# A change to a kernel

A Trainium2 kernel in raw Bass. Each change is traced through the code before it is run; then its result is given, and at the end why.

## The inputs

From the reference program:

~~~python
D_MODEL = 1024
BATCH = 1
SEQ = 512
DEPTH = 1
GRID_W = 64
CTX_LEN = 256
MLA_HEADS = 8
QK_NOPE = 64
QK_ROPE = 32
QK_DIM = QK_NOPE + QK_ROPE
V_DIM = 64
Q_LORA = 384
KV_LORA = 256
ROPE_THETA = 10000.0
Q_BLOCK = 128
F_GROUPS = 4
F_GROUP_DIM = 128
D_F = F_GROUPS * F_GROUP_DIM
OFF_Q = 0
OFF_KV = OFF_Q + Q_LORA
OFF_KPE = OFF_KV + KV_LORA
OFF_F = OFF_KPE + QK_ROPE
OFF_GA = OFF_F + D_F
OFF_GB = OFF_GA + D_MODEL
N_IN = OFF_GB + D_MODEL
N_EXPERTS = 16
D_EXPERT = 512
CAPACITY_FACTOR = 2
EPS = 1e-6
LRU_HEADS = 16
LRU_HEAD_DIM = 64
D_LRU = LRU_HEADS * LRU_HEAD_DIM
SC_GROUPS = 8
SC_GROUP_DIM = 64
D_SC = SC_GROUPS * SC_GROUP_DIM
D_MIX = D_LRU + D_SC
D_IN = 2 * D_LRU + 3 * D_SC
LRU_CONV_WIDTH = 4
SC_CONV_WIDTH = 3
RG_C = 8.0
D_FF = 3 * D_MODEL
FFN_CONV_WIDTH = 3
_drawn_inputs = setup_inputs
def setup_inputs(seed=0):
    out = dict(first_inputs(seed))
    for name, value in second_inputs(seed + 1).items():
        if name != "x":
            out[name + "_2"] = value
    return out
def setup_inputs(seed=0):
    import zlib
    import numpy as np
    out = dict(_drawn_inputs(seed))
    spreads = {}
    factors = {'ctx': 5.746,
     'c_ctx': 4.001,
     'b_mod': 3.425,
     'norm1_g': 8.0,
     'q_a_norm_g': 8.0,
     'kv_a_norm_g': 8.0,
     'w_q_up': 3.367,
     'q_norm_g': 8.0,
     'k_norm_g': 8.0,
     'norm2_g': 7.982,
     'norm1_g_2': 3.651,
     'lru_ba_2': 64.0,
     'lru_bx_2': 64.0,
     'norm2_g_2': 22.408,
     'final_g_2': 7.484,
     'lru_conv_b_2': 8.0}
    for name, (base, spread) in spreads.items():
        noise = np.random.default_rng([zlib.crc32(name.encode()), seed]).standard_normal(out[name].shape)
        drawn = base * np.exp(spread * noise) if base else spread * noise
        out[name] = __import__('jax').numpy.asarray(drawn.astype(out[name].dtype))
    for name, factor in factors.items():
        out[name] = (out[name] * factor).astype(out[name].dtype)
    return out
~~~

## The kernel

This version passes the check below. Parts that the changes do not touch are left out, as marked.

~~~python
import concourse.bass as bass
from concourse import mybir
from contextlib import ExitStack
F32 = mybir.dt.float32
F32R = mybir.dt.float32r
I32 = mybir.dt.int32
ALU = mybir.AluOpType
ACT = mybir.ActivationFunctionType
AX = mybir.AxisListType
P = 128
T = 512
TC = 256
TK = T + TC
D = 1024
KD = D // P
EPS = 1e-6
H = 8
# ... lines 18 to 24 left out
TT = T // P
# ... lines 26 to 29 left out
PAIRS = NE // 2
LRU = 8
SC = 4
FF = 3072 // P
QUARTERS = 4
FQ = FF // QUARTERS
# ... lines 36 to 42 left out
B = 128
# ... lines 44 to 58 left out
        self.at = {}
    def add(self, *name):
        assert name not in self.at, name
        self.at[name] = len(self.at)
# ... lines 63 to 68 left out
        self.tiles = Order()
        self.bank, self.freed, self.prev = [], [], []
# ... lines 71 to 75 left out
    def phase(self, nb):
        self.nb, self.start = nb, len(self.tiles)
# ... lines 78 to 92 left out
    def freed_count(self, t):
        return self.freed[t][1]
def section_start(name, split_only):
    n = 0
    for s, k, split in SECTIONS:
# ... lines 98 to 103 left out
    for _, k, split in SECTIONS:
# ... lines 105 to 110 left out
SPLIT0 = {s: section_start(s, True) for s, _, sp in SECTIONS if sp}
RAW_N = {s: sum(k for _, k, _ in SECTIONS[:i]) for i, (s, _, _) in enumerate(SECTIONS)}
RAW0 = {s: section_start(s, False) for s, _, sp in SECTIONS}
LAST_SPLIT = SPLIT0["w_in_2"]
# ... lines 115 to 119 left out
def blocks(base, first, count, width=B):
    return range(base + first // CH, base + (first + count * width - 1) // CH + 1)
# ... lines 122 to 163 left out
SPLITS = split_steps()
# ... lines 165 to 172 stand in the diff
    for g in range(4):
# ... lines 174 to 249 left out
    def combine(i, j):
# ... lines 251 to 257 left out
    for i in range(PAIRS):
# ... lines 259 to 269 left out
        p.add("act_t", i, by=("act_t_done", i + 1), bank=2)
# ... lines 271 to 295 stand in the diff
    p.phase(5)
    for q in range(QUARTERS):
# ... lines 298 to 303 left out
PLAN = make_plan()
TILE = PLAN.tiles
LAST = PLAN.last_user
NSPLIT = len(RAW_OF_SPLIT)
def split_due(c):
    n = RAW_OF_SPLIT[c] - NRAW
# ... lines 310 to 316 stand in the diff
SPLIT_DUE = [split_due(c) for c in range(NSPLIT)]
FFN0 = TILE["ff_g", 0, 0]
FFN_TILES = 2 * FQ + KD
FFN_CHUNKS = 9
def build(nc, stream, cols_d, x_d, ctx_d, router_d, wab_d, rope_d, rot_d, dftc_d, ident_d, iota_d, out):
    with ExitStack() as ctx:
        base = 16512
        def at(name, kb, shape, dt=F32):
            return nc.alloc_sbuf_tensor_at(name, shape, dt, offset=base + int(kb * 1024))
        def sem(name):
            return ctx.enter_context(nc.semaphore(name))
# ... lines 328 to 331 left out
        R = 80
        x1 = at("x1", R + 96, [P, KD, T])
        cols = at("cols", R + 122.75, [P, NCOLS])
        mod = at("mod", R + 124.25, [P, 48, 2])
# ... lines 336 to 349 left out
        h_hi = at("h_hi", R + 0, [P, KD, T], F32R)
        h_lo = at("h_lo", R + 16, [P, KD, T], F32R)
# ... lines 352 to 401 left out
        m_hi = at("m_hi", R + 0, [P, KD, T], F32R)
# ... lines 403 to 408 stand in the diff
        h2t = at("h2t", R + 56, [P, TT, D])
# ... lines 410 to 418 left out
        slots = at("slots", R + 118, [NE, T])
# ... lines 420 to 425 left out
        aff_m = at("aff_m", R + 122.5625, [P, TT])
# ... lines 427 to 436 stand in the diff
        wab = at("wab", R + 112, [P, 2, LRU, P])
        ysc_hi = at("ysc_hi", R + 80, [P, SC, T], F32R)
        ysc_lo = at("ysc_lo", R + 88, [P, SC, T], F32R)
        sc_c = at("sc_c", R + 112, [P, T])
        sc_cx = at("sc_cx", R + 114, [P, T])
        sc_acc = at("sc_acc", R + 116, [P, T])
# ... lines 443 to 458 stand in the diff
        ex_used = sem("ex_used")
# ... lines 460 to 464 left out
        freed_act = sem("freed_act")
        freed_dve = sem("freed_dve")
        hi_done = sem("hi_done")
        lo_done = sem("lo_done")
# ... lines 469 to 473 left out
        modb_done = sem("modb_done")
# ... lines 475 to 480 left out
        sq_done = sem("sq_done")
        sq_summed = sem("sq_summed")
        pre_done = sem("pre_done")
# ... lines 484 to 490 left out
        resid_done = sem("resid_done")
# ... lines 492 to 494 left out
        bc_full = sem("bc_full")
# ... lines 496 to 504 left out
        silu_e = sem("silu_e")
        act_done = sem("act_done")
        act_t_done = sem("act_t_done")
        conv_done = sem("conv_done")
        a_sq_done = sem("a_sq_done")
# ... lines 510 to 517 left out
        sp_done = sem("sp_done")
# ... lines 519 to 528 stand in the diff
        def bank(*name):
            return psum[:, PLAN.bank[TILE[name]], :]
        def full(eng, *name):
            eng.wait_ge(tile_full, TILE[name] + 1)
        @block.sync
        def _(sp):
# ... lines 535 to 547 left out
            def refill(n):
                split, k = CHUNKS[n - NRAW]
# ... lines 550 to 562 left out
                    sp.wait_ge(tile_full, LAST["split", LAST_SPLIT - NHL + (m - NRAW) // 2] + 1)
# ... lines 564 to 573 left out
        def _(pool):
            nc.gpsimd.memset(ones[:], 1.0).then_inc(ones_done, 1)
            def lo(c, slot, raw_slot):
# ... lines 577 to 582 stand in the diff
# ... lines 583 to 610 left out
            def modulation_b():
# ... lines 612 to 614 left out
                def chunk(i, c):
                    slot = (n + c) % NRAW
                    pool.wait_ge(raw_full[slot], i * 16 + 16 * ((n + c) // NRAW + 1))
                    for m in range(2):
                        w = raw[:, slot, m * KD * B:(m + 1) * KD * B].rearrange("p (k c) -> p k c", k=KD)
                        ins = nc.gpsimd.tensor_tensor(w, w, x_cond, ALU.mult)
# ... lines 621 to 641 left out
        def _(pe):
            mm = nc.tensor.matmul
            seen = [0]
            def open_tile(*name):
                t = TILE[name]
                prev = PLAN.prev[t]
                if prev is not None:
                    pe.wait_ge(freeing[PLAN.freed[prev][0]], PLAN.freed_count(prev))
                return psum[:, PLAN.bank[t], :]
            def weights(base, off, width):
                c, o = base + off // CH, off % CH
                assert o + width <= CH
                if c + 1 > seen[0]:
                    pe.wait_ge(w_lo_done, c + 1)
                    seen[0] = c + 1
                return w_hi[:, c % NHL, o:o + width], w_lo[:, c % NHL, o:o + width]
            def mm3(o, w, x, start, stop):
                mm(o, w[0], x[0], start=start, stop=False)
                mm(o, w[0], x[1], start=False, stop=False)
                return mm(o, w[1], x[0], start=False, stop=stop)
            def done(ins):
                ins.then_inc(tile_full, 1)
            def project(o, base, off, width, ks, x_of):
                for i, k in enumerate(ks):
                    last = mm3(o, weights(base, off + i * width, width), x_of(k), i == 0, i == len(ks) - 1)
                return last
# ... lines 668 to 671 left out
                o = open_tile("mod", g)
# ... lines 673 to 691 left out
            def columns(o, at, src, tiles, rows=P, start=True, stop=True):
                for t in range(tiles):
                    last = mm(o[:, at + t:at + t + 1], src[:, t * P:(t + 1) * P], one[0:rows, :],
                              start=start and t == 0, stop=stop, skip_group_check=True)
                return last
            def broadcast(o, at, tiles, rows=P):
                for t in range(tiles):
                    last = mm(o[0:rows, t * P:(t + 1) * P], rcol[:, at + t:at + t + 1].to_broadcast([P, rows]), ident[:],
                              start=True, stop=True)
                return last
            rcols = [0]
            def wait_rcol():
                rcols[0] += 1
                pe.wait_ge(rcol_done, rcols[0])
# ... lines 706 to 715 left out
            o, o2 = open_tile("bc_x"), open_tile("bc_c")
            wait_rcol()
            done(broadcast(o, 0, TT))
            done(broadcast(o2, TT, 2))
# ... lines 720 to 732 stand in the diff
# ... lines 733 to 869 left out
            project_two((open_tile("attn_o", 0), open_tile("attn_o", 1)),
                        lambda i, k: weights(SPLIT0["wo"], (i * 4 + k) * B, B), att_x, SPLITS["attn", 0], 4)
# ... lines 872 to 884 stand in the diff
                        lambda i, k: weights(SPLIT0["w_out"], (i * 8 + k) * B, B), merged_x, SPLITS["m", 0])
# ... lines 886 to 893 stand in the diff
# ... lines 894 to 927 left out
                o = open_tile("gates", i)
# ... lines 929 to 938 left out
                o = open_tile("combine", i, j)
# ... lines 940 to 961 left out
            for i in range(PAIRS):
# ... lines 963 to 967 left out
                o = open_tile("gate_e", i)
# ... lines 969 to 993 left out
                for half in range(2):
                    o = open_tile("ye", i, half)
                    for c in range(2):
                        last = two_blocks(o, a_of, m0 + 8 + 2 * half + c, 2 * c, FE)
# ... lines 998 to 1006 stand in the diff
                    o = open_tile(name, j)
# ... lines 1008 to 1038 stand in the diff
                if t < 0:
                    pe.wait_ge(resid_done, q * KD + RES2 + t + KD + 1)
                elif t < 2 * FQ:
# ... lines 1042 to 1048 stand in the diff
                    if c + 1 > got[0]:
                        pe.wait_ge(w_lo_done, q * FFN_CHUNKS + ffc + c + 1)
                        got[0] = c + 1
# ... lines 1052 to 1058 stand in the diff
                        bank_free(q, t + 1)
                        for k in range(FQ):
                            pe.wait_ge(lo_done, q * FQ + SPLITS["ff", 0, k] + 1)
# ... lines 1062 to 1069 left out
                    bank_free(q, t)
# ... lines 1071 to 1088 stand in the diff
            nsplit = [0]
            def split_weights(t):
# ... lines 1091 to 1100 left out
            def take(*name):
                split_weights(TILE[name])
                full(act, *name)
                return bank(*name)
            def hi(dst, src, **kw):
                A(dst, src, ACT.Identity if "bias" in kw else ACT.Copy, **kw).then_inc(hi_done, 1)
            pres = [0]
            def hi_of_pre(dst, src, **kw):
                pres[0] += 1
                act.wait_ge(pre_done, pres[0])
                hi(dst, src, **kw)
# ... lines 1112 to 1210 left out
            for j in range(KD):
                split_weights(TILE["attn_o", j])
                if j >= 1:
# ... lines 1214 to 1228 stand in the diff
            for j in range(KD):
                act.wait_ge(h2_pre, j + 1)
                A(h2[:, j, :], h2[:, j, :], ACT.Identity, bias=mod[:, 3 * KD + j, 0:1]).then_inc(h2_done, 1)
# ... lines 1232 to 1248 left out
            for i in range(PAIRS):
# ... lines 1250 to 1252 left out
                A(gate_s[:], bank("gate_e", i), ACT.Silu).then_inc(silu_e, 1)
# ... lines 1254 to 1268 stand in the diff
                    act.wait_ge(lru_b_done, j)
                A(e_i[:], take("lru_i", j), ACT.Sigmoid, bias=col("lru_bx_2", j)).then_inc(freed_act, 1)
                act.wait_ge(freed_act, PLAN.freed_count(TILE["lru_r", j]))
                A(lru_v[:, j, :], lru_a[:, j, :], ACT.Tanh, scale=c8[:, j:j + 1]).then_inc(av_done, 1)
            def lru_decay():
                for j in range(LRU):
                    A(lru_a[:, j, :], lru_a[:, j, :], ACT.Exp, scale=nc8[:, j:j + 1]).then_inc(act_seq, 1)
                    act.wait_ge(act_seq, 4 + j + 1)
                    if j >= 2:
                        act.wait_ge(v_ready, j - 1)
                    A(a_sq[:, j % 2, :], lru_a[:, j, :], ACT.Square).then_inc(a_sq_done, 1)
                act.wait_ge(v_ready, LRU)
                for j in range(LRU):
                    A(lru_v[:, j, :], lru_v[:, j, :], ACT.Sqrt).then_inc(mult_done, 1)
            act.wait_ge(sp_done, 1)
# ... lines 1284 to 1302 stand in the diff
                hi(ysc_hi[:, j, :], sc_y[:])
# ... lines 1304 to 1324 stand in the diff
            assert pres[0] == pf
            for q in range(QUARTERS):
# ... lines 1327 to 1333 stand in the diff
                        A(acc[:, g % 2, :], o, ACT.Copy, scale=wcol).then_inc(acc_done, 1)
                    act.wait_ge(accg_done, g + 1)
                    A(ff_gl[:, g % 2, :], acc_g[:, g % 2, :], ACT.Gelu_apprx_tanh).then_inc(glu_done, 1)
                    act.wait_ge(pre_done, pf + g + 1)
                    if i == 0 and q >= 1:
                        full(act, "ff_o", q - 1, KD - 1)
# ... lines 1340 to 1346 stand in the diff
        @block.vector
        def _(dve):
            V = nc.vector
            n = [0]
            def link(ins):
                n[0] += 1
                ins.then_inc(dve_seq, 1)
                dve.wait_ge(dve_seq, n[0])
            def pre_(ins):
                ins.then_inc(pre_done, 1)
            def lo(dst, src, hi_part, *name):
                dve.wait_ge(hi_done, SPLITS[name] + 1)
                return V.tensor_tensor(dst, src, hi_part.bitcast(F32), ALU.subtract)
            def take(*name):
                full(dve, *name)
                return bank(*name)
            def free(ins):
                ins.then_inc(freed_dve, 1)
# ... lines 1365 to 1367 left out
                free(V.tensor_tensor(mod[:, 4 * g:4 * g + 4, :], take("mod", g)[:, 0:8].rearrange("p (m c) -> p m c", c=2),
                                     b, ALU.add))
# ... lines 1370 to 1393 left out
            def modulation_x(c):
                dve.wait_ge(raw_full[c % NRAW], 16 * (c // NRAW + 1))
                for k in range(KD):
# ... lines 1397 to 1399 left out
                    else:
                        ins = V.scalar_tensor_tensor(out=macc_x[:, c, :], in0=w, scalar=s, in1=macc_x[:, c, :],
# ... lines 1402 to 1421 left out
            def norm(count, pre_of, mk_pre, mk_lo):
                for j in range(count + 1):
                    if j < count:
                        pre_(mk_pre(j))
                    if j >= 1:
                        mk_lo(j - 1).then_inc(lo_done, 1)
            def mk0(src, a, r, w):
                def f(j):
                    if j >= 2:
                        dve.wait_ge(lo_done, SPLITS[w, j - 2] + 1)
                    elif w == "hc":
                        dve.wait_ge(lo_done, SPLITS["h", KD - 2 + j] + 1)
                    return V.scalar_tensor_tensor(out=pre[:, j % 2, 0:src.shape[2]], in0=src[:, j, :], scalar=a[:, j:j + 1],
                                                  in1=r, op0=ALU.mult, op1=ALU.mult)
                return f
            def lo0(dst, hi_t, i, w, width):
                def f(j):
                    dve.wait_ge(hi_done, SPLITS[w, j] + 1)
                    return V.scalar_tensor_tensor(out=dst[:, j, :], in0=pre[:, j % 2, 0:width], scalar=mod[:, j, i:i + 1],
                                                  in1=hi_t[:, j, :].bitcast(F32), op0=ALU.add, op1=ALU.subtract)
# ... lines 1442 to 1555 left out
            def residual(j, name, base, scale=None):
                o = take(*name)
                if scale is None:
                    ins = V.tensor_tensor(x1[:, j, :], o, x1[:, j, :], ALU.add)
                else:
                    ins = V.scalar_tensor_tensor(out=x1[:, j, :], in0=o, scalar=scale, in1=x1[:, j, :],
                                                 op0=ALU.mult, op1=ALU.add)
                ins.then_inc(resid_done, 1)
            nrms = [0]
            def inverse():
# ... lines 1566 to 1577 stand in the diff
            lg = take("logits")[:, 0:TT * NE].rearrange("p (t e) -> p t e", t=TT)
            link(V.tensor_reduce(aff_m[:], lg, AX.X, ALU.max))
            V.tensor_tensor(aff[:], lg, aff_m[:].unsqueeze(2).to_broadcast([P, TT, NE]), ALU.subtract).then_inc(logit_max, 1)
# ... lines 1581 to 1604 left out
            def combined(i, j):
                residual(j, ("combine", i, j), 0, mod[:, 5 * KD + j, 0:1])
# ... lines 1607 to 1617 left out
            for i in range(PAIRS):
# ... lines 1619 to 1637 left out
                for half in range(2):
                    dve.wait_ge(hi_done, SPLITS["ye", i, half] + 1)
                    w = slice(half * T, half * T + T)
# ... lines 1641 to 1661 stand in the diff
# ... lines 1662 to 1669 left out
# ... lines 1670 to 1677 stand in the diff
                u = conv_u[:, j % 3, :]
                tap = lambda k: col("lru_conv_w_2", k * LRU + j)
# ... lines 1680 to 1684 left out
                V.scalar_tensor_tensor(out=u[:, 3:T], in0=o[:, 0:T - 3], scalar=tap(0), in1=u[:, 3:T],
                                       op0=ALU.mult, op1=ALU.add).then_inc(conv_done, 1)
            def lru_gates(j):
                dve.wait_ge(freed_act, PLAN.freed_count(TILE["lru_i", j]))
                V.tensor_tensor(lru_b[:, j, :], e_i[:], conv_u[:, j % 3, :], ALU.mult).then_inc(lru_b_done, 1)
            def lru_decay(j):
                dve.wait_ge(a_sq_done, j + 1)
                V.scalar_tensor_tensor(out=lru_v[:, j, :], in0=a_sq[:, j % 2, :], scalar=1.0, in1=lru_v[:, j, :],
# ... lines 1693 to 1706 stand in the diff
                link(V.tensor_scalar(sc_acc[:], sc_cx[:], tap(2), None, ALU.mult))
                for k in (1, 0):
# ... lines 1709 to 1714 stand in the diff
                dve.wait_ge(lo_done, SPLITS["y_sc", j] + 1)
# ... lines 1716 to 1718 left out
            for j in range(LRU):
                dve.wait_ge(mult_done, j + 1)
                link(V.tensor_tensor(lru_b[:, j, :], lru_b[:, j, :], lru_v[:, j, :], ALU.mult))
# ... lines 1722 to 1739 stand in the diff
                    if i < FQ:
                        g = q * FQ + i
# ... lines 1742 to 1747 stand in the diff
# ... lines 1748 to 1757 left out
                    if i >= 1:
                        g = q * FQ + i - 1
# ... lines 1760 to 1766 stand in the diff
def kernel(**inputs):
# ... lines 1768 to 1772 left out
    def tiles(w, m=B):
# ... lines 1774 to 1784 left out
    norm = 1.0 / np.sqrt(T * P)
# ... lines 1786 to 1793 left out
        an = (pos.astype(f)[:, None] * inv[None, :]).astype(f)
        an = np.concatenate([an, an], axis=1).T
# ... lines 1796 to 1804 left out
    mod = tiles(w_mod)
# ... lines 1806 to 1828 left out
    w2 = a["w_in_2"][0]
# ... lines 1830 to 1879 left out
~~~

## The check

Each version is built for the chip and then run in the instruction-level simulator with its race detector on. The run must end, and the outputs must be finite and agree with the reference within bounds. A version can fail by a data race, a semaphore race, a deadlock, NaN or inf, wrong values, a read of memory that it has not written, or a refusal by the build. The simulator fills memory that was never written with NaN and refuses most reads of bytes that still belong to an earlier tile.

## Change 1, to the kernel above

~~~diff
--- before.py
+++ after.py
@@ -165,8 +165,10 @@
 GROUPS = PAIRS // 2
 RES2 = 2 * KD + PAIRS * KD
 PRE_Q = 2 * KD + QL + KL
-PRE_SC = PRE_Q + 2 * H + 2 * KD
-PRE_FF = PRE_SC + SC + LRU + KD
+PRE_SC = PRE_Q + 2 * H + KD
+PRE_FF = PRE_SC + SC + LRU
+GATES_AFTER = {3: (0,), 4: (1, 2), 5: (3,), 6: (4,), 7: (5,)}
+GATES_LAST = (6, 7)
 def make_plan():
     p = Plan()
     s1 = SPLIT0["s1"]
@@ -271,25 +273,27 @@
         xe(i, 1)
         for half in range(2):
             p.add("ye", i, half, by=("lo_done", SPLITS["ye", i, half] + 1), bank=3 + half)
-    p.phase(6)
     for j in range(KD):
-        p.add("combine", PAIRS - 1, j, by=("resid_done", RES2 - KD + j + 1))
+        p.add("combine", PAIRS - 1, j, by=("resid_done", RES2 - KD + j + 1), bank=(0, 1, 2, 5)[j % 4])
     w = SPLIT0["w_in_2"]
+    def lru_gates(i):
+        p.add("lru_r", i, by="act")
+        p.add("lru_i", i, by="act")
     for j in range(LRU):
-        p.add("lru_x", j, by=("conv_done", j + 1), split=blocks(w, j * 8 * B, 8))
-        if j >= 2:
-            p.add("lru_r", j - 2, by="act")
-            p.add("lru_i", j - 2, by="act")
+        if j == 2:
+            p.phase(6)
+        p.add("lru_x", j, by=("conv_done", j + 1), split=blocks(w, j * 8 * B, 8), bank=3 + j if j < 2 else None)
+        for i in GATES_AFTER.get(j, ()):
+            lru_gates(i)
     for j in range(SC):
-        p.add("sc_c", j, by="act", split=blocks(w, (LRU + 3 * j) * 8 * B, 8))
+        p.add("sc_c", j, split=blocks(w, (LRU + 3 * j) * 8 * B, 8))
         if j == 0:
-            for i in (LRU - 2, LRU - 1):
-                p.add("lru_r", i, by="act")
-                p.add("lru_i", i, by="act")
+            for i in GATES_LAST:
+                lru_gates(i)
         p.add("sc_x", j, split=blocks(w, (LRU + 3 * j + 1) * 8 * B, 8))
         p.add("sc_b", j, by=("pre_done", PRE_SC + j + 1), split=blocks(w, (LRU + 3 * j + 2) * 8 * B, 8))
     for j in range(LRU):
-        p.add("lru_gate", j, by="act", split=blocks(w, (LRU + 3 * SC + j) * 8 * B, 8))
+        p.add("lru_gate", j, by=("gl_in", j + 1), split=blocks(w, (LRU + 3 * SC + j) * 8 * B, 8))
     for j in range(KD):
         p.add("mix_o", j, by=("resid_done", RES2 + j + 1), split=blocks(SPLIT0["w_out_2"], j * 12 * B, 12))
     w = SPLIT0["ffn"]
@@ -310,7 +314,7 @@
     due = [LAST["split", c - NHL] + 1] if c >= NHL else [0]
     due += [LAST["raw", k] + 1 for sp, k in CHUNKS[:max(n + 1, 0)] if not sp]
     if c >= SPLIT0["w_in_2"]:
-        due.append(TILE["ye", PAIRS - 1, 1] + 1)
+        due.append(TILE["gate_e", PAIRS - 1] + 1)
     if SPLIT0["wo"] <= c < SPLIT0["w_in_2"]:
         due.append(TILE["sT", H - 1, 3 if c == SPLIT0["wo"] else 5])
     return max(due)
@@ -403,6 +407,7 @@
         m_lo = at("m_lo", R + 16, [P, KD, T], F32R)
         m_tmp = at("m_tmp", R + 42, [P, 2, T])
         sq = at("sq", R + 48, [P, 2, T])
+        sq_2 = at("sq_2", R + 48, [P, 4, T])
         h2 = at("h2", R + 80, [P, KD, T])
         h2t_hi = at("h2t_hi", R + 16, [P, TT, D], F32R)
         h2t_lo = at("h2t_lo", R + 32, [P, TT, D], F32R)
@@ -427,10 +432,11 @@
         aff_s = at("aff_s", R + 122.59375, [P, TT])
         top8 = at("top8", R + 122.625, [NE, 8])
         affs = at("affs", R + 116, [P, TT, 2 * NE], F32R)
-        lru_a = at("lru_a", R + 32, [P, LRU, T])
+        lru_a = at("lru_a", R + 0, [P, LRU, T])
         lru_v = at("lru_v", R + 48, [P, LRU, T])
         lru_b = at("lru_b", R + 64, [P, LRU, T])
-        g_pre = at("g_pre", R + 80, [P, 2, T])
+        b_hi = at("b_hi", R + 16, [P, KD, T], F32R)
+        b_lo = at("b_lo", R + 32, [P, KD, T], F32R)
         conv_u = at("conv_u", R + 84, [P, 3, T])
         e_i = at("e_i", R + 90, [P, T])
         a_sq = at("a_sq", R + 118, [P, 2, T])
@@ -443,16 +449,16 @@
         sc_y = at("sc_y", R + 94, [P, T])
         gl = at("gl", R + 112, [P, 2, T])
         y_pre = at("y_pre", R + 116, [P, 2, T])
-        ylru_hi = at("ylru_hi", R + 32, [P, LRU, T], F32R)
+        ylru_hi = at("ylru_hi", R + 0, [P, LRU, T], F32R)
         ylru_lo = at("ylru_lo", R + 64, [P, LRU, T], F32R)
-        ff_hi = at("ff_hi", R + 32, [P, FQ, T], F32R)
-        ff_lo = at("ff_lo", R + 44, [P, FQ, T], F32R)
-        acc_g = at("acc_g", R + 56, [P, 2, T])
-        acc_u = at("acc_u", R + 60, [P, 2, T])
-        ff_gl = at("ff_gl", R + 64, [P, 2, T])
-        ff_pre = at("ff_pre", R + 68, [P, 2, T])
-        sq_last = at("sq_last", R + 72, [P, 2, T])
-        y_out = at("y_out", R + 0, [P, KD, T])
+        ff_hi = at("ff_hi", R + 48, [P, FQ, T], F32R)
+        ff_lo = at("ff_lo", R + 60, [P, FQ, T], F32R)
+        acc_g = at("acc_g", R + 0, [P, 2, T])
+        acc_u = at("acc_u", R + 4, [P, 2, T])
+        ff_gl = at("ff_gl", R + 8, [P, 2, T])
+        ff_pre = at("ff_pre", R + 12, [P, 2, T])
+        sq_last = at("sq_last", R + 80, [P, 4, T])
+        y_out = at("y_out", R + 16, [P, KD, T])
         psum = nc.alloc_psum_tensor("psum", [P, 8, T], F32)
         raw_full = [sem(f"raw_full{i}") for i in range(NRAW)]
         ex_full = [sem(f"ex_full{i}") for i in range(NEX)]
@@ -519,10 +525,14 @@
         y_done = sem("y_done")
         out_done = sem("out_done")
         z_done = sem("z_done")
+        gl_in = sem("gl_in")
+        gl_done = sem("gl_done")
+        ffz_done = sem("ffz_done")
         freeing = {"act": freed_act, "dve": freed_dve, "lo_done": lo_done, "resid_done": resid_done,
                    "qk_raw": qk_raw, "logit_max": logit_max, "act_done": act_done, "conv_done": conv_done,
                    "pre_done": pre_done, "accg_done": accg_done, "accu_done": accu_done,
-                   "modb_done": modb_done, "silu_e": silu_e, "act_t_done": act_t_done}
+                   "modb_done": modb_done, "silu_e": silu_e, "act_t_done": act_t_done,
+                   "gl_in": gl_in}
         block = ctx.enter_context(nc.Block())
         def col(name, j=0, n=1):
             return cols[:, COLS[name] + j:COLS[name] + j + n]
@@ -577,6 +587,8 @@
                 pool.wait_ge(w_hi_done, c + 1)
                 if LAST_SPLIT <= c < LAST_SPLIT + NHL:
                     pool.wait_ge(ex_used, PAIRS * EX_CHUNKS - NEX + NRAW + 2 * (c - LAST_SPLIT) + 2)
+                if c == LAST_SPLIT + 2:
+                    pool.wait_ge(lo_done, SPLITS["g", KD - 1] + 1)
                 nc.gpsimd.tensor_tensor(w_lo[:, slot, :], raw[:, raw_slot, :], w_hi[:, slot, :].bitcast(F32),
                                         ALU.subtract).then_inc(w_lo_done, 1)
             def token_lo():
@@ -720,13 +732,15 @@
             s1 = SPLIT0["s1"]
             hx = lambda k: (h_hi[:, k, :], h_lo[:, k, :])
             hcx = lambda k: (hc_hi[:, k, :], hc_lo[:, k, :])
-            def project_two(o2, w_of, x_of, splits, tiles=KD):
+            def project_two(o2, w_of, x_of, splits, tiles=KD, behind=None):
                 for k in range(tiles):
                     pe.wait_ge(lo_done, (splits + k if isinstance(splits, int) else splits[k]) + 1)
                     for i in range(2):
                         last = mm3(o2[i], w_of(i, k), x_of(k), k == 0, k == tiles - 1)
                         if k == tiles - 1:
                             done(last)
+                    if behind is not None:
+                        behind(k)
             ks = range(KD)
             project_two((open_tile("cq", 0), open_tile("cq", 1)),
                         lambda i, k: weights(s1, S1_QKV + (i * KD + k) * B, B), hx, SPLITS["h", 0])
@@ -872,13 +886,13 @@
             for j in range(2, KD):
                 done(project(open_tile("attn_o", j), SPLIT0["wo"], j * 4 * B, B, range(4), att_x))
             nsums = [0]
-            def sum_squares(j, buf, first, last_one):
+            def sum_squares(j, buf, slots=2):
                 nsums[0] += 1
                 pe.wait_ge(sq_done, SQ0 + nsums[0])
-                columns(psum[:, 7, :], 0, buf[:, j % 2, :], TT, start=first, stop=last_one).then_inc(sq_summed, 1)
-                if last_one:
-                    wait_rcol()
-                    broadcast(psum[:, 6, :], 0, TT).then_inc(bc_full, 1)
+                columns(psum[:, 7, :], 0, buf[:, j % slots, :], TT, start=j == 0, stop=j == KD - 1).then_inc(sq_summed, 1)
+            def rstd_rows():
+                wait_rcol()
+                broadcast(psum[:, 6, :], 0, TT).then_inc(bc_full, 1)
             SQ0 = 2 + QL + 2 * KL
             merged_x = lambda k: (m_hi[:, k, :], m_lo[:, k, :])
             project_two((open_tile("merged", 0), open_tile("merged", 1)),
@@ -886,8 +900,9 @@
             for j in range(1, KD):
                 if j >= 2:
                     done(project(open_tile("merged", j), SPLIT0["w_out"], j * 8 * B, B, ks, merged_x))
-                sum_squares(j - 1, sq, j == 1, False)
-            sum_squares(KD - 1, sq, False, True)
+                sum_squares(j - 1, sq)
+            sum_squares(KD - 1, sq)
+            rstd_rows()
             o = open_tile("logits")
             for k in range(KD):
                 pe.wait_ge(h2_done, k + 1)
@@ -998,9 +1013,6 @@
                     done(last)
             for j in range(KD):
                 combine(PAIRS - 1, j, first=j == 0)
-                if j >= 1:
-                    sum_squares(j - 1, sq, j == 1, False)
-            sum_squares(KD - 1, sq, False, True)
             w2 = SPLIT0["w_in_2"]
             def gates(j):
                 for g, name in enumerate(("lru_r", "lru_i")):
@@ -1008,31 +1020,37 @@
                     if g == 0:
                         pe.wait_ge(conv_done, j + 1)
                     done(mm(o, wab[:, g, j, :], conv_u[:, j % 3, :], start=True, stop=True))
+            bx = lambda k: (b_hi[:, k, :], b_lo[:, k, :])
+            def sums_behind(k):
+                if k >= 1:
+                    sum_squares(k - 1, sq_2, 4)
             project_two((open_tile("lru_x", 0), open_tile("lru_x", 1)),
-                        lambda i, k: weights(w2, (i * KD + k) * B, B), hx, SPLITS["g", 0])
+                        lambda i, k: weights(w2, (i * KD + k) * B, B), bx, SPLITS["g", 0], behind=sums_behind)
+            sum_squares(KD - 1, sq_2, 4)
             for j in range(2, LRU):
-                done(project(open_tile("lru_x", j), w2, j * 8 * B, B, ks, hx))
+                done(project(open_tile("lru_x", j), w2, j * 8 * B, B, ks, bx))
                 if j == 2:
+                    rstd_rows()
+                if j == 3:
                     pe.wait_ge(wab_in, 16)
-                gates(j - 2)
+                for i in GATES_AFTER.get(j, ()):
+                    gates(i)
             for j in range(SC):
                 for i, name in enumerate(("sc_c", "sc_x", "sc_b")):
-                    done(project(open_tile(name, j), w2, (LRU + 3 * j + i) * 8 * B, B, ks, hx))
+                    done(project(open_tile(name, j), w2, (LRU + 3 * j + i) * 8 * B, B, ks, bx))
                     if i == 0 and j == 0:
-                        gates(LRU - 2)
-                        gates(LRU - 1)
+                        for g in GATES_LAST:
+                            gates(g)
             for j in range(LRU):
-                done(project(open_tile("lru_gate", j), w2, (LRU + 3 * SC + j) * 8 * B, B, ks, hx))
+                done(project(open_tile("lru_gate", j), w2, (LRU + 3 * SC + j) * 8 * B, B, ks, bx))
             mix_x = lambda k: (ysc_hi[:, k, :], ysc_lo[:, k, :]) if k < SC else \
                 (ylru_hi[:, k - SC, :], ylru_lo[:, k - SC, :])
             project_two((open_tile("mix_o", 0), open_tile("mix_o", 1)),
                         lambda i, k: weights(SPLIT0["w_out_2"], (i * 12 + k) * B, B), mix_x,
                         [SPLITS["y_sc", k] if k < SC else SPLITS["y_lru", k - SC] for k in range(SC + LRU)], SC + LRU)
-            for j in range(1, KD):
-                if j >= 2:
-                    done(project(open_tile("mix_o", j), SPLIT0["w_out_2"], j * 12 * B, B, range(12), mix_x))
-                sum_squares(j - 1, sq, j == 1, False)
-            sum_squares(KD - 1, sq, False, True)
+            for j in range(2, KD):
+                done(project(open_tile("mix_o", j), SPLIT0["w_out_2"], j * 12 * B, B, range(12), mix_x))
+                sum_squares(j - 2, sq_2, 4)
             ffc = SPLIT0["ffn"]
             def bank_free(q, t):
                 t -= 5
@@ -1042,7 +1060,7 @@
                     pe.wait_ge((accg_done, accu_done)[t % 2], q * FQ + t // 2 + 1)
                 else:
                     pe.wait_ge(resid_done, q * KD + RES2 + KD + t - 2 * FQ + 1)
-            def quarter(q):
+            def quarter(q, behind=lambda t: None):
                 got = [0]
                 def ww(off):
                     c, o = off // CH, off % CH
@@ -1052,7 +1070,8 @@
                     return w_hi[:, (ffc + c) % NHL, o:o + B], w_lo[:, (ffc + c) % NHL, o:o + B]
                 bank_free(q, 0)
                 bank_free(q, 1)
-                project_two((psum[:, 0, :], psum[:, 1, :]), lambda i, k: ww((i * KD + k) * B), hx, SPLITS["g2", 0])
+                project_two((psum[:, 0, :], psum[:, 1, :]), lambda i, k: ww((i * KD + k) * B), bx, SPLITS["g2", 0])
+                behind(1)
                 for t in range(2, FFN_TILES):
                     if t == 2 * FQ:
                         bank_free(q, t)
@@ -1071,18 +1090,30 @@
                     o = psum[:, t % 5, :]
                     if t < 2 * FQ:
                         for k in range(KD):
-                            last = mm3(o, ww((t * KD + k) * B), hx(k), k == 0, k == KD - 1)
+                            last = mm3(o, ww((t * KD + k) * B), bx(k), k == 0, k == KD - 1)
                     else:
                         j = t - 2 * FQ
                         for k in range(FQ):
                             last = mm3(o, ww((2 * FQ * KD + j * FQ + k) * B), (ff_hi[:, k, :], ff_lo[:, k, :]),
                                        k == 0, k == FQ - 1)
                     done(last)
-            with pe.Fori(0, QUARTERS - 1) as q:
+                    behind(t)
+            def norm_behind(t):
+                if t == 1:
+                    sum_squares(KD - 2, sq_2, 4)
+                    sum_squares(KD - 1, sq_2, 4)
+                if t == 2:
+                    rstd_rows()
+            def last_behind(t):
+                if t >= 2 * FQ + 2:
+                    sum_squares(t - 2 * FQ - 2, sq_last, 4)
+            quarter(0, norm_behind)
+            with pe.Fori(1, QUARTERS - 1) as q:
                 quarter(q)
-            quarter(QUARTERS - 1)
-            for j in range(KD):
-                sum_squares(j, sq_last, j == 0, j == KD - 1)
+            quarter(QUARTERS - 1, last_behind)
+            sum_squares(KD - 2, sq_last, 4)
+            sum_squares(KD - 1, sq_last, 4)
+            rstd_rows()
         @block.scalar
         def _(act):
             A = nc.scalar.activation
@@ -1214,15 +1245,17 @@
                     hi_of_pre(m_hi[:, j - 1, :], m_tmp[:, (j - 1) % 2, :])
             hi_of_pre(m_hi[:, KD - 1, :], m_tmp[:, (KD - 1) % 2, :])
             nsq = [0]
-            def residual_squares(names, buf, base):
+            def residual_squares(names, buf, base, slots=2, part=None):
                 for j in range(KD):
                     if names is not None:
                         split_weights(TILE[names + (j,)])
                     act.wait_ge(resid_done, base + j + 1)
-                    if nsq[0] >= 2:
-                        act.wait_ge(sq_summed, nsq[0] - 1)
+                    if part is not None:
+                        hi(b_hi[:, j, :], x1[:, j, :], scale=col(part, j))
+                    if j >= slots:
+                        act.wait_ge(sq_summed, nsq[0] - slots + 1)
                     nsq[0] += 1
-                    A(buf[:, j % 2, :], x1[:, j, :], ACT.Square).then_inc(sq_done, 1)
+                    A(buf[:, j % slots, :], x1[:, j, :], ACT.Square).then_inc(sq_done, 1)
                 if names is not None:
                     split_weights(TILE[names + (KD - 1,)] + 1)
             residual_squares(("merged",), sq, KD)
@@ -1254,15 +1287,14 @@
                 if i // 2 + 1 < GROUPS:
                     dispatched(i // 2 + 1, i % 2 * 2)
                     dispatched(i // 2 + 1, i % 2 * 2 + 1)
+                if i == PAIRS - 1:
+                    split_weights(TILE["ye", i, 0])
                 act.wait_ge(freed_dve, PLAN.freed_count(TILE["gates", i]))
                 for half in range(2):
                     full(act, "ye", i, half)
                     hi(ye_hi[:, i % 2, half * T:half * T + T], bank("ye", i, half), scale=gcol[:, i:i + 1])
-            split_weights(TILE["combine", PAIRS - 1, 0])
             act.dma_start(wab[:], wab_d).then_inc(wab_in, 16)
-            residual_squares(("combine", PAIRS - 1), sq, RES2 - KD)
-            for j in range(KD):
-                hi_of_pre(h_hi[:, j, :], g_pre[:, j % 2, :])
+            residual_squares(("combine", PAIRS - 1), sq_2, RES2 - KD, 4, "norm1_g_2")
             def lru_gates(j):
                 A(lru_a[:, j, :], take("lru_r", j), ACT.Sigmoid, bias=col("lru_ba_2", j)).then_inc(freed_act, 1)
                 if j >= 1:
@@ -1284,19 +1316,13 @@
             A(sp_z, sp_z, ACT.Exp, scale=-1.0).then_inc(act_seq, 1)
             for j in range(LRU):
                 split_weights(TILE["lru_x", j])
-                if j >= 2:
-                    lru_gates(j - 2)
+                for i in GATES_AFTER.get(j, ()):
+                    lru_gates(i)
             for j in range(SC):
-                o = take("sc_c", j)
-                if j >= 1:
-                    full(act, "sc_x", j - 1)
-                    act.wait_ge(freed_dve, PLAN.freed_count(TILE["sc_x", j - 1]))
-                else:
-                    full(act, "lru_i", LRU - 1)
-                A(sc_c[:], o, ACT.Copy).then_inc(freed_act, 1)
+                split_weights(TILE["sc_c", j])
                 if j == 0:
-                    lru_gates(LRU - 2)
-                    lru_gates(LRU - 1)
+                    for i in GATES_LAST:
+                        lru_gates(i)
                 split_weights(TILE["sc_x", j])
                 split_weights(TILE["sc_b", j])
                 act.wait_ge(pre_done, PRE_SC + j + 1)
@@ -1304,21 +1330,16 @@
                 if j == 0:
                     lru_decay()
             for j in range(LRU):
-                o = take("lru_gate", j)
-                if j >= 2:
-                    act.wait_ge(pre_done, PRE_SC + SC + j - 1)
-                else:
-                    act.wait_ge(lo_done, SPLITS["y_sc", SC - 1] + 1)
-                A(gl[:, j % 2, :], o, ACT.Gelu_apprx_tanh).then_inc(freed_act, 1)
+                split_weights(TILE["lru_gate", j])
+                act.wait_ge(gl_in, j + 1)
+                A(gl[:, j % 2, :], gl[:, j % 2, :], ACT.Gelu_apprx_tanh).then_inc(gl_done, 1)
                 if j >= 1:
                     act.wait_ge(pre_done, PRE_SC + SC + j)
                     hi(ylru_hi[:, j - 1, :], y_pre[:, (j - 1) % 2, :])
             act.wait_ge(pre_done, PRE_SC + SC + LRU)
             hi(ylru_hi[:, LRU - 1, :], y_pre[:, (LRU - 1) % 2, :])
             pres[0] = PRE_SC + SC + LRU
-            residual_squares(("mix_o",), sq, RES2)
-            for j in range(KD):
-                hi_of_pre(h_hi[:, j, :], ff_pre[:, j % 2, :])
+            residual_squares(("mix_o",), sq_2, RES2, 4, "norm2_g_2")
             nc.scalar.preload_act_table(ACT.Gelu_apprx_tanh)
             cw = COLS["ffn_conv_w_2"]
             pf = PRE_FF
@@ -1327,7 +1348,9 @@
                 for i in range(FQ):
                     g = q * FQ + i
                     for half, name, acc in ((0, "ff_g", acc_g), (1, "ff_u", acc_u)):
-                        o = take(name, q, i)
+                        split_weights(TILE[name, q, i])
+                        o = bank(name, q, i)
+                        act.wait_ge(ffz_done, 2 * g + half + 1)
                         wcol = cols[:, cw + half * 3 * FF + 2 * FF + g:cw + half * 3 * FF + 2 * FF + g + 1]
                         if g >= 2:
                             act.wait_ge(pre_done, pf + g - 1)
@@ -1340,7 +1363,7 @@
                     hi(ff_hi[:, i, :], ff_pre[:, g % 2, :])
                 for j in range(KD):
                     split_weights(TILE["ff_o", q, j])
-            residual_squares(None, sq_last, RES2 + 4 * KD)
+            residual_squares(None, sq_last, RES2 + 4 * KD, 4)
             for j in range(KD):
                 act.wait_ge(y_done, 1 + j)
                 act.dma_start(out[:, j, :], y_out[:, j, :]).then_inc(out_done, 16)
@@ -1566,12 +1589,24 @@
                 nrms[0] += 1
                 dve.wait_ge(sq_summed, nrms[0] * KD)
                 inverse_norms(psum[:, 7, :], TT, [(0, TT, 1.0 / D)], None)
+            def rstd_rows():
                 dve.wait_ge(bc_full, nrms[0])
                 return psum[:, 6, :]
+            def residual_parts(name, base, gain, part, scale_of):
+                for j in range(KD + 1):
+                    if j < KD:
+                        residual(j, name + (j,), base, scale_of(j))
+                    if j >= 1:
+                        k = j - 1
+                        dve.wait_ge(hi_done, SPLITS[part, k] + 1)
+                        V.scalar_tensor_tensor(out=b_lo[:, k, :], in0=x1[:, k, :], scalar=col(gain, k),
+                                               in1=b_hi[:, k, :].bitcast(F32), op0=ALU.mult, op1=ALU.subtract)\
+                            .then_inc(lo_done, 1)
             dve.wait_ge(x_again, 16)
             for j in range(KD):
                 residual(j, ("merged", j), KD, mod[:, 2 * KD + j, 0:1])
-            rstd = inverse()
+            inverse()
+            rstd = rstd_rows()
             for j in range(KD):
                 V.scalar_tensor_tensor(out=h2[:, j, :], in0=x1[:, j, :], scalar=a2[:, j:j + 1], in1=rstd,
                                        op0=ALU.mult, op1=ALU.mult).then_inc(h2_pre, 1)
@@ -1641,21 +1676,11 @@
                     V.scalar_tensor_tensor(out=ye_lo[:, i % 2, w], in0=bank("ye", i, half), scalar=gcol[:, i:i + 1],
                                            in1=ye_hi[:, i % 2, w].bitcast(F32), op0=ALU.mult, op1=ALU.subtract)\
                         .then_inc(lo_done, 1)
-            for j in range(KD):
-                combined(PAIRS - 1, j)
             lam = col("lru_lambda_2", 0, LRU)
             link(V.tensor_scalar(sp_s, lam, -1.0, None, ALU.mult))
             V.tensor_tensor(sp_z, lam, sp_s, ALU.max).then_inc(sp_done, 1)
-            rstd = inverse()
-            def gain(src, dst, g, name):
-                def f(j):
-                    if j >= 2:
-                        dve.wait_ge(lo_done, SPLITS[name, j - 2] + 1)
-                    return V.scalar_tensor_tensor(out=dst[:, j % 2, :], in0=src[:, j, :], scalar=col(g, j), in1=rstd,
-                                                  op0=ALU.mult, op1=ALU.mult)
-                return f
-            norm(KD, None, gain(x1, g_pre, "norm1_g_2", "g"),
-                 lambda j: lo(h_lo[:, j, :], g_pre[:, j % 2, :], h_hi[:, j, :], "g", j))
+            residual_parts(("combine", PAIRS - 1), RES2 - KD, "norm1_g_2", "g", lambda j: mod[:, 5 * KD + j, 0:1])
+            inverse()
             dve.wait_ge(act_seq, 4)
             link(V.tensor_scalar(sp_s2, sp_z, 2.0, None, ALU.add))
             link(V.reciprocal(sp_s2, sp_s2))
@@ -1670,8 +1695,10 @@
             link(V.scalar_tensor_tensor(out=sp_p, in0=sp_p, scalar=2.0, in1=sp_s, op0=ALU.mult, op1=ALU.add))
             link(V.tensor_scalar(c8, sp_p, 8.0, None, ALU.mult))
             link(V.tensor_scalar(nc8, sp_p, -8.0, None, ALU.mult))
+            rstd = rstd_rows()
             def lru_conv(j):
                 o = take("lru_x", j)
+                link(V.tensor_tensor(o, o, rstd, ALU.mult))
                 if j >= 3:
                     full(dve, "lru_i", j - 3)
                     dve.wait_ge(lru_b_done, j - 2)
@@ -1693,14 +1720,18 @@
                                        op0=ALU.add, op1=ALU.mult).then_inc(v_ready, 1)
             for j in range(LRU):
                 lru_conv(j)
-                if j >= 2:
-                    lru_gates(j - 2)
+                for i in GATES_AFTER.get(j, ()):
+                    lru_gates(i)
             for j in range(SC):
+                o = take("sc_c", j)
                 if j == 0:
-                    lru_gates(LRU - 2)
-                    lru_gates(LRU - 1)
+                    for i in GATES_LAST:
+                        lru_gates(i)
+                    full(dve, "lru_i", LRU - 1)
+                link(V.tensor_tensor(o, o, rstd, ALU.mult))
+                free(V.tensor_tensor(sc_c[:], o, rstd, ALU.mult))
+                dve.wait_ge(freed_dve, PLAN.freed_count(TILE["sc_c", j]))
                 o = take("sc_x", j)
-                dve.wait_ge(freed_act, PLAN.freed_count(TILE["sc_c", j]))
                 free(V.tensor_tensor(sc_cx[:], o, sc_c[:], ALU.mult))
                 dve.wait_ge(freed_dve, PLAN.freed_count(TILE["sc_x", j]))
                 tap = lambda k: col("sc_conv_w_2", k * SC + j)
@@ -1709,6 +1740,7 @@
                     s = 2 - k
                     link(V.scalar_tensor_tensor(out=sc_acc[:, s:T], in0=sc_cx[:, 0:T - s], scalar=tap(k),
                                                 in1=sc_acc[:, s:T], op0=ALU.mult, op1=ALU.add))
+                link(V.tensor_tensor(sc_acc[:], sc_acc[:], rstd, ALU.mult))
                 o = take("sc_b", j)
                 pre_(V.tensor_tensor(sc_y[:], o, sc_acc[:], ALU.mult))
                 lo(ysc_lo[:, j, :], sc_y[:], ysc_hi[:, j, :], "y_sc", j).then_inc(lo_done, 1)
@@ -1722,18 +1754,18 @@
                 link(V.tensor_tensor_scan(lru_v[:, j, :], lru_a[:, j, :], lru_b[:, j, :], 0.0, ALU.mult, ALU.add))
             for j in range(LRU + 1):
                 if j < LRU:
-                    dve.wait_ge(freed_act, PLAN.freed_count(TILE["lru_gate", j]))
-                    if j >= 2:
-                        dve.wait_ge(lo_done, SPLITS["y_lru", j - 2] + 1)
-                    pre_(V.tensor_tensor(y_pre[:, j % 2, :], lru_v[:, j, :], gl[:, j % 2, :], ALU.mult))
+                    o = take("lru_gate", j)
+                    V.tensor_tensor(gl[:, j % 2, :], o, rstd, ALU.mult).then_inc(gl_in, 1)
                 if j >= 1:
-                    lo(ylru_lo[:, j - 1, :], y_pre[:, (j - 1) % 2, :], ylru_hi[:, j - 1, :], "y_lru", j - 1)\
-                        .then_inc(lo_done, 1)
-            for j in range(KD):
-                residual(j, ("mix_o", j), RES2)
-            rstd = inverse()
-            norm(KD, None, gain(x1, ff_pre, "norm2_g_2", "g2"),
-                 lambda j: lo(h_lo[:, j, :], ff_pre[:, j % 2, :], h_hi[:, j, :], "g2", j))
+                    k = j - 1
+                    dve.wait_ge(gl_done, k + 1)
+                    if k >= 2:
+                        dve.wait_ge(lo_done, SPLITS["y_lru", k - 2] + 1)
+                    pre_(V.tensor_tensor(y_pre[:, k % 2, :], lru_v[:, k, :], gl[:, k % 2, :], ALU.mult))
+                    lo(ylru_lo[:, k, :], y_pre[:, k % 2, :], ylru_hi[:, k, :], "y_lru", k).then_inc(lo_done, 1)
+            residual_parts(("mix_o",), RES2, "norm2_g_2", "g2", lambda j: None)
+            inverse()
+            rstd = rstd_rows()
             cw = COLS["ffn_conv_w_2"]
             for q in range(QUARTERS):
                 for i in range(FQ + 1):
@@ -1742,6 +1774,7 @@
                         for half, name, acc in ((0, "ff_g", acc_g), (1, "ff_u", acc_u)):
                             tap = lambda k: cols[:, cw + half * 3 * FF + k * FF + g:cw + half * 3 * FF + k * FF + g + 1]
                             o = take(name, q, i)
+                            V.tensor_tensor(o, o, rstd, ALU.mult).then_inc(ffz_done, 1)
                             dve.wait_ge(acc_done, 2 * g + half + 1)
                             a = acc[:, g % 2, :]
                             link(V.scalar_tensor_tensor(out=a[:, 1:T], in0=o[:, 0:T - 1], scalar=tap(1), in1=a[:, 1:T],
@@ -1760,7 +1793,8 @@
                         lo(ff_lo[:, i - 1, :], ff_pre[:, g % 2, :], ff_hi[:, i - 1, :], "ff", q, i - 1).then_inc(lo_done, 1)
                 for j in range(KD):
                     residual(j, ("ff_o", q, j), RES2 + (1 + q) * KD)
-            rstd = inverse()
+            inverse()
+            rstd = rstd_rows()
             for j in range(KD):
                 V.scalar_tensor_tensor(out=y_out[:, j, :], in0=x1[:, j, :], scalar=col("final_g_2", j), in1=rstd,
                                        op0=ALU.mult, op1=ALU.mult).then_inc(y_done, 1)
~~~

### Trace

1. Hunks, in diff order.
- Constants: PRE_SC and PRE_FF each lose norm counts; GATES_AFTER and GATES_LAST are new.
- Plan: last combine tiles go to banks 0, 1, 2, 5; lru_x 0 and 1 to banks 3 and 4; `p.phase(6)` moves to lru_x 2; sc_c is freed by the default, lru_gate by gl_in.
- split_due: the w_in_2 bound becomes gate_e.
- Buffers: sq_2 R+48 (4 slots); lru_a and ylru_hi R+0; b_hi R+16; b_lo R+32; ff_hi R+48; ff_lo R+60; acc_g, acc_u, ff_gl, ff_pre R+0 to R+16; sq_last R+80; y_out R+16.
- Semaphores: gl_in, gl_done, ffz_done.
- Pool: one extra lo_done wait at LAST_SPLIT+2.
- PE: project_two gets `behind`; sum_squares and rstd_rows are split apart; sums run behind projections; the first and last quarters are unrolled.
- ACT: residual_squares writes b_hi; the gates are rescheduled; gelu works in place on gl.
- DVE: residual_parts writes b_lo; projections are multiplied by rstd afterwards.

2. Is PRE_SC right? The old g_pre norm did KD pre_done increments and is gone, so PRE_SC drops one KD. PRE_FF loses its further KD in the same way with the g2 norm. The assert `pres[0] == pf` compares PRE_SC+SC+LRU with PRE_FF: equal.

3. Do the sums and the four-slot buffer deadlock? ACT enters the combine norm with nsq = 8. At j=4 it waits sq_summed >= 8-4+1 = 5, then squares. That wait is low: the sum that read slot 0 of this norm is number 9. The code, however, increments nsq at each j, so at j=4 nsq is 12 before the increment and the wait is 9.

4. Correcting step 3: four squares have already raised nsq from 8 to 12, so the value is 12-4+1 = 9, the first sum of this norm. At j=7 it is 12, the fourth. PE issues sum 0 behind k=1, which needs lo_done for g 1 and ACT's square 0; at j ACT waits for sum j-4, behind k=j-3, so b parts 4 to 7 do not depend on it circularly. inverse waits 8, 16, 24, 32; PE gives eight per norm (mix: 0 to 5 in the loop, 6 and 7 in norm_behind). Consistent.

5. Is b_hi written over live h2t_hi (R+16) or b_lo over h2t_lo (R+32)? ACT writes b_hi 0 after `act.wait_ge(resid_done, base + j + 1)`, the first last-pair combine. PE issued that combine after all expert dispatches, and its matmuls complete in order. This is closed for those readers; other tenants lie in lines left out.

6. Later overlaps. ylru_hi at R+0 replaces lru_a: its first hi follows a pre_done issued after every scan. acc_g at R+0 is written after `act.wait_ge(ffz_done, 2 * g + half + 1)`, which follows the ff tile and hence PE's reads of ylru_hi. y_out at R+16 replaces b_hi: DVE writes after the last bc_full, behind all quarters. sq_last at R+80 follows the mix_o reads of ysc_hi.

7. Is the algebra right? g parts hold x1*gain without rstd. lru_x is multiplied once. For sc, c gets rstd twice, x none, the convolution result once, b none: three factors in all, as needed. lru_gate gets one, each ff projection one. The values agree.

8. gl slots: DVE writes gl 0, gl 1, then y_pre 0, then gl 2 into slot 0. The read of slot 0 for y_pre 0 precedes it on the queue, and ACT's gelu 0 is behind gl_done 1. For ACT's gelu this is closed by `dve.wait_ge(gl_done, k + 1)`; for DVE's own read, by the hi_done wait in `lo`, since ACT's hi of y_pre 0 waits for that product's pre_done.

9. Operand legality: `V.tensor_tensor(o, o, rstd, ALU.mult)` has o in a PSUM bank and rstd = `psum[:, 6, :]`. The Trainium skill's PSUM page says VectorE may take at most one tensor input from PSUM, and that the second is read as zeros with no error. The same holds for `free(V.tensor_tensor(sc_c[:], o, rstd, ...))` and for `V.tensor_tensor(gl[:, j % 2, :], o, rstd, ...)`. On the chip this is wrong. Whether the builder refuses it or the simulator models it is not shown.

10. Which banks does the new phase give? PE reads FFN tiles at `psum[:, t % 5, :]` while ACT reads `bank(name, q, i)` from the plan after `p.phase(5)`, so the plan's unpinned bank is (index - start) % nb. Old phase 6 before mix_o: 8 combine + 8 lru_x + 16 gates + 12 sc + 8 lru_gate = 52, and 52 % 6 = 4. So mix_o 0..7 sat in banks 4,5,0,1,2,3,4,5. New phase starts at lru_x 2: 6 + 16 + 12 + 8 = 42, and 42 % 6 = 0. So mix_o 0..7 sit in banks 0,1,2,3,4,5,0,1.

11. Do the FFN's hand-written waits still fit? bank_free does `t -= 5` and, below zero, waits resid_done >= q*KD + RES2 + t + KD + 1. For q=0, t=0 that is RES2+4; t=1 gives RES2+5; t=2 gives RES2+6. Old: bank 0 was last used by mix_o 2 (needs RES2+3), bank 1 by mix_o 3 (RES2+4): covered. New: bank 0 is last used by mix_o 6 (needs RES2+7), bank 1 by mix_o 7 (needs RES2+8). The printed waits fall short by 3 each.

12. Does another wait close it? Before quarter 0 PE runs `sum_squares(j - 2, sq_2, 4)` with j=7, which waits for square 5, and through ACT for resid_done RES2+6. Then project_two waits lo_done for g2 0. DVE's residual_parts issues residual 0, residual 1, lo 0, so that proves only RES2+2. The removed `sum_squares(KD - 1, sq, False, True)` used to wait for square 7, thus RES2+8, and then for the reciprocal column; norm_behind does this only after tiles 0 and 1. The weight wait is on ffc's first chunk. ACT makes its hi part when it is due; an order after RES2+8 would need that to fall at mix_o 7 plus one, after the residual loop. w_out_2 is 96 blocks, 16 per chunk, so its last chunk alone has its last use at mix_o 7. That would need NHL = 1, while the Pool lines name a chunk LAST_SPLIT+2 beside `c < LAST_SPLIT + NHL`. NHL is left out, but the wait is no such fence for any NHL of 2 or more.

13. Walk it: PE completes mix_o 7 in bank 1, does sum 5 and, once its waits pass, writes bank 0 with three matmuls and then bank 1 with start set. DVE's `residual(7, ...)` reads bank 1 for mix_o 7 with no order before that write, and it comes after six lo steps and their hi waits. PE may overwrite the result, and the two engines share a bank and quadrant. The PSUM page counts TensorE write against VectorE read there as a collision.

14. Remaining places: later quarters use distance-5 waits on phase 5 tiles, 20 per quarter, still aligned. The rewrites of bank 6 by rstd_rows come only after wait_rcol, which follows all DVE uses of the older rstd. The Pool wait at LAST_SPLIT+2 gates blocks 32 to 47 (lru_x 4 and 5), not chunk 0, so the g parts can finish without it.

15. Weighing: the phase shift leaves mix_o 6 and 7 unprotected in banks 0 and 1 against ff tiles 0 and 1 of quarter 0, and printed lines establish that. The double PSUM input could surface sooner as a refusal or as wrong values, but that rests on unseen tool behaviour. The forecast is a data race on PSUM.

Verdict before the run: it fails with a data race (chance of passing: 7 in 100).

### Result

The version was refused by the build.

~~~text
AssertionError: tensor_tensor: in0 and in1 cannot both be in PSUM; an instruction reads at most one non-scalar input from PSUM (copy one to SBUF first)
  line 1910, in kernel: build(nc, *aps, out)
  line 1370, in build: @block.vector
  line 1722, in _: lru_conv(j)
  line 1701, in lru_conv: link(V.tensor_tensor(o, o, rstd, ALU.mult))
~~~

## Trying a fix

Step 9 found this fault: in `lru_conv`, in0 is projection `o` and in1 is `rstd`, bank 6. The `sc_c`, `gl` and `ffz_done` multiplies repeat it. They need an SBUF `rstd`; R+120 serves, recopied after `a_sq` dies. Two separate hidden faults are mended alongside.

~~~diff
--- before.py
+++ after.py
@@ -438,5 +438,6 @@
         b_hi = at("b_hi", R + 16, [P, KD, T], F32R)
         b_lo = at("b_lo", R + 32, [P, KD, T], F32R)
-        conv_u = at("conv_u", R + 84, [P, 3, T])
+        conv_u = at("conv_u", R + 82, [P, 4, T])
+        rstd_s = at("rstd_s", R + 120, [P, T])
         e_i = at("e_i", R + 90, [P, T])
         a_sq = at("a_sq", R + 118, [P, 2, T])
@@ -1020,5 +1021,5 @@
                     if g == 0:
                         pe.wait_ge(conv_done, j + 1)
-                    done(mm(o, wab[:, g, j, :], conv_u[:, j % 3, :], start=True, stop=True))
+                    done(mm(o, wab[:, g, j, :], conv_u[:, j % 4, :], start=True, stop=True))
             bx = lambda k: (b_hi[:, k, :], b_lo[:, k, :])
             def sums_behind(k):
@@ -1108,4 +1109,5 @@
                 if t >= 2 * FQ + 2:
                     sum_squares(t - 2 * FQ - 2, sq_last, 4)
+            pe.wait_ge(resid_done, RES2 + KD)
             quarter(0, norm_behind)
             with pe.Fori(1, QUARTERS - 1) as q:
@@ -1593,4 +1595,7 @@
                 dve.wait_ge(bc_full, nrms[0])
                 return psum[:, 6, :]
+            def rstd_in_sbuf():
+                link(V.tensor_copy(rstd_s[:], rstd_rows()))
+                return rstd_s[:]
             def residual_parts(name, base, gain, part, scale_of):
                 for j in range(KD + 1):
@@ -1696,12 +1701,12 @@
             link(V.tensor_scalar(c8, sp_p, 8.0, None, ALU.mult))
             link(V.tensor_scalar(nc8, sp_p, -8.0, None, ALU.mult))
-            rstd = rstd_rows()
+            rstd = rstd_in_sbuf()
             def lru_conv(j):
                 o = take("lru_x", j)
                 link(V.tensor_tensor(o, o, rstd, ALU.mult))
-                if j >= 3:
-                    full(dve, "lru_i", j - 3)
-                    dve.wait_ge(lru_b_done, j - 2)
-                u = conv_u[:, j % 3, :]
+                if j >= 4:
+                    full(dve, "lru_i", j - 4)
+                    dve.wait_ge(lru_b_done, j - 3)
+                u = conv_u[:, j % 4, :]
                 tap = lambda k: col("lru_conv_w_2", k * LRU + j)
                 link(V.tensor_scalar(u, o, tap(3), col("lru_conv_b_2", j), ALU.mult, ALU.add))
@@ -1714,5 +1719,5 @@
             def lru_gates(j):
                 dve.wait_ge(freed_act, PLAN.freed_count(TILE["lru_i", j]))
-                V.tensor_tensor(lru_b[:, j, :], e_i[:], conv_u[:, j % 3, :], ALU.mult).then_inc(lru_b_done, 1)
+                V.tensor_tensor(lru_b[:, j, :], e_i[:], conv_u[:, j % 4, :], ALU.mult).then_inc(lru_b_done, 1)
             def lru_decay(j):
                 dve.wait_ge(a_sq_done, j + 1)
@@ -1725,4 +1730,7 @@
             for j in range(SC):
                 o = take("sc_c", j)
+                if j == 1:
+                    dve.wait_ge(v_ready, LRU)
+                    rstd_in_sbuf()
                 if j == 0:
                     for i in GATES_LAST:
@@ -1766,5 +1774,5 @@
             residual_parts(("mix_o",), RES2, "norm2_g_2", "g2", lambda j: None)
             inverse()
-            rstd = rstd_rows()
+            rstd = rstd_in_sbuf()
             cw = COLS["ffn_conv_w_2"]
             for q in range(QUARTERS):
~~~

Every scaling multiply now reads one PSUM tensor. `lru_conv(3)` waited for `lru_b_done` 1, which DVE's own later `lru_gates(0)` gives; four `conv_u` slots from R+82 end that deadlock. PE's wait for RES2+KD closes steps 11 to 13. R+120 to R+122 is overwritten by `a_sq` only after the `sc_y` 0 product, then refilled. The risk is a tenant, alias or weight order in lines left out; passing looks somewhat likelier than not. Chance of passing: 62 in 100.

The patched version passed the check.

The pass confirms that copying `rstd` to SBUF clears the refusal. The four `conv_u` slots and PE's wait for `RES2 + KD` were not tested alone. The patched version was not run on a chip. It cures the fault at the price of three copies of `rstd` to SBUF, and PE no longer starts quarter 0 before the last mix residual. The fix's sentence "Every scaling multiply now reads one PSUM tensor" is false: the `sc_acc` product reads none.

## Why change 1 failed

The rule that decides the case is the limit of one tensor input from PSUM for a VectorE instruction. The builder enforces it, and the Trainium skill's PSUM page states it. Before the change, `gain` and the final scaling paired `rstd` with `x1`, an SBUF tensor, so the same row in bank 6 was a legal operand. The last norm still does so and needs no copy.

On a chip. The build refuses this version, so no program exists and nothing reaches a chip.

The trace in hindsight. Step 9 had the failing line and the limit, then left it with "Whether the builder refuses it or the simulator models it is not shown". Step 15 set it behind a race. A build check precedes any run, and the check's own text lists "a refusal by the build", so this pairing should have been ranked first. Step 10 says that PE reads the FFN tiles at `psum[:, t % 5, :]`; PE writes them there, and its bank counts do not depend on the word.

No step visited the order of convolutions and gates on DVE. `lru_conv(3)` waits `dve.wait_ge(lru_b_done, j - 2)`, that is 1, yet `lru_gates(0)` gives the first increment and stands after it on the same engine through `GATES_AFTER`. By the code that is a certain deadlock; no run reached it. The patched version needs gate 0 only before `lru_conv(4)`, and `GATES_AFTER` places it after `lru_conv(3)`.

The bank race of steps 10 to 13 has correct arithmetic (52 and 42 tiles), but no run showed it. The patched version closes it with PE's wait on `resid_done` before quarter 0.

To carry over. When a scaling moves from an SBUF operand to a matmul result, check where the scale itself lives: a VectorE instruction may take at most one tensor input from PSUM (per-partition scalars do not count), and the build checks this ahead of any race. When work is moved behind a later step on one engine, check that no wait in that step needs it.
